# A change to a kernel

A Trainium2 kernel in Tile for eight cores. Each change is traced through the code before it is run; then its result is given, and at the end why.

## The inputs

From the reference program:

~~~python
D_MODEL = 2048
BATCH = 1
SEQ = 256
DEPTH = 2
N_MIXERS = 2
N_META = 16
FNET_GROUPS = 8
SSD_EXPAND = 2
D_INNER = SSD_EXPAND * D_MODEL
SSD_HEAD_DIM = 64
SSD_HEADS = D_INNER // SSD_HEAD_DIM
SSD_GROUPS = 8
SSD_STATE = 128
CONV_WIDTH = 5
CHUNK = 256
GN = SSD_GROUPS * SSD_STATE
CONV_DIM = D_INNER + 2 * GN
D_IN_PROJ = D_INNER + CONV_DIM + 2 * SSD_HEADS
D_FF = (((8 * D_MODEL + 2) // 3 + 255) // 256) * 256
N_FNET = (DEPTH + 1) // 2
N_SSD = DEPTH // 2
EPS = 1e-6
kernel_name = "hybrid_fnet_ssd_meta_encoder"
_drawn_inputs = setup_float32
def setup_float32(seed: int = 0) -> dict:
    key = jax.random.key(0)
    ks = jax.random.split(key, 18)
    f32 = jnp.float32
    nrm = lambda k, shape, s: jax.random.normal(k, shape, f32) * s
    dt0 = jnp.exp(jax.random.uniform(ks[9], (N_SSD, 2, SSD_HEADS), f32, math.log(1e-3), math.log(1e-1)))
    return {
        "x": nrm(ks[0], (BATCH, SEQ, D_MODEL), 1.0),
        "meta_tokens": nrm(ks[1], (N_META, D_MODEL), 1.0),
        "norm_mix_w": 1.0 + nrm(ks[2], (DEPTH, D_MODEL), 0.02),
        "norm_ffn_w": 1.0 + nrm(ks[3], (DEPTH, D_MODEL), 0.02),
        "norm_final_w": 1.0 + nrm(ks[4], (D_MODEL,), 0.02),
        "fnet_w_out": nrm(ks[5], (N_FNET, D_MODEL, D_MODEL), D_MODEL ** -0.5),
        "ssd_w_in": nrm(ks[6], (N_SSD, D_MODEL, D_IN_PROJ), D_MODEL ** -0.5),
        "ssd_conv_w": nrm(ks[7], (N_SSD, CONV_WIDTH, CONV_DIM), CONV_WIDTH ** -0.5),
        "ssd_conv_b": nrm(ks[8], (N_SSD, CONV_DIM), 0.01),
        "ssd_dt_bias": dt0 + jnp.log(-jnp.expm1(-dt0)),
        "ssd_a_log": jnp.log(jax.random.uniform(ks[10], (N_SSD, 2, SSD_HEADS), f32, 1.0, 16.0)),
        "ssd_d": 1.0 + nrm(ks[11], (N_SSD, SSD_HEADS), 0.02),
        "ssd_norm_w": 1.0 + nrm(ks[12], (N_SSD, D_INNER), 0.02),
        "ssd_w_out": nrm(ks[13], (N_SSD, D_INNER, D_MODEL), D_INNER ** -0.5),
        "ffn_w_gate": nrm(ks[14], (DEPTH, D_MODEL, D_FF), D_MODEL ** -0.5),
        "ffn_w_up": nrm(ks[15], (DEPTH, D_MODEL, D_FF), D_MODEL ** -0.5),
        "ffn_w_down": nrm(ks[16], (DEPTH, D_FF, D_MODEL), D_FF ** -0.5),
    }
def setup_float32(seed=0):
    import zlib
    import numpy as np
    out = dict(_drawn_inputs(seed))
    spreads = {}
    factors = {'norm_ffn_w': 3.086,
     'norm_final_w': 2.862,
     'ssd_conv_b': 5.805,
     'ssd_d': 8.0,
     'ssd_norm_w': 4.537}
    for name, (base, spread) in spreads.items():
        noise = np.random.default_rng([zlib.crc32(name.encode()), seed]).standard_normal(out[name].shape)
        drawn = base * np.exp(spread * noise) if base else spread * noise
        out[name] = __import__('jax').numpy.asarray(drawn.astype(out[name].dtype))
    for name, factor in factors.items():
        out[name] = (out[name] * factor).astype(out[name].dtype)
    return out
def setup_inputs():
    return {k: jnp.asarray(v).astype(jnp.bfloat16) for k, v in setup_float32(0).items()}
~~~

## The kernel

This version passes the check below.

~~~python
import math
import ml_dtypes
import numpy as np
import concourse.tile as tile
from concourse import mybir
from concourse.bass import ds
ALL = ("core_a", "core_b", "hbm")
BF = mybir.dt.bfloat16
F32 = mybir.dt.float32
I32 = mybir.dt.int32
ACT = mybir.ActivationFunctionType
ALU = mybir.AluOpType
GROUPS = [list(range(8))]
EPS = 1e-6
NM = 16
TA = 144
TB = 128
L = 272
SQ_D = math.sqrt(2048.0)
SQ_G = math.sqrt(512.0)
WINDOW = 3
PIECES = ((0, 192), (192, 64))
def input_shard_spec():
    return {
        "norm_mix_w": (None, ALL),
        "norm_ffn_w": (None, ALL),
        "norm_final_w": (ALL,),
        "fnet_w_out": (None, None, ALL),
        "ssd_dt_bias": (None, None, ALL),
        "ssd_a_log": (None, None, ALL),
        "ssd_d": (None, ALL),
        "ssd_norm_w": (None, ALL),
        "ssd_w_out": (None, None, ALL),
        "ffn_w_gate": (None, None, ALL),
        "ffn_w_up": (None, None, ALL),
        "ffn_w_down": (None, None, ALL),
    }
def _tables():
    bf = ml_dtypes.bfloat16
    i = np.arange(128)[:, None]
    j = np.arange(128)[None, :]
    tri = np.stack([i == j, i > j, i < j, i <= j, i >= j, i + j == 127], 1).astype(np.float32)
    d = np.arange(256)
    ang = 2 * np.pi * ((d[:, None] * d[None, :129]) % 256) / 256
    cs = np.concatenate([np.cos(ang), np.sin(ang)], 1) / 16.0
    cs = cs.reshape(2, 128, 258).transpose(1, 0, 2)
    t = np.arange(L)
    ang = 2 * np.pi * ((t[:, None] * t[None, :]) % L) / L
    dl = np.stack([np.cos(ang), -np.sin(ang)], 1) / math.sqrt(L)
    dlm = dl[:NM]
    dlr = dl[NM:].reshape(2, 128, 2, L).transpose(1, 0, 2, 3)
    sel = (np.arange(24)[:, None] % 3 == np.arange(3)[None, :]).astype(np.float32)
    c = lambda a: np.ascontiguousarray(a).astype(bf)
    return c(tri), c(cs), c(dlm), c(dlr), sel
def kernel(tc, ins, outs):
    nc = tc.nc
    E = mybir.EngineType
    with (
        tc.sbuf_pool(name="sb", bufs=1) as sb,
        tc.sbuf_pool(name="tmp", bufs=2) as tmp,
        tc.psum_pool(name="psum", bufs=7) as psum,
        tc.psum_pool(name="psz", bufs=1) as psz,
        tc.manual_schedule(engines={E.PE, E.Activation, E.DVE, E.Pool, E.SP}),
    ):
        _body(tc, nc, ins, outs, sb, tmp, psum, psz)
def _body(tc, nc, ins, outs, sb, tmp, psum, psz):
    out = outs[0]
    mm = nc.tensor.matmul
    vec = nc.vector
    act = nc.scalar
    def ps(name="ps"):
        return psum.tile([128, 512], F32, name="ps", tag="ps")
    def bc_mid(ap, n):
        return ap.unsqueeze(1).to_broadcast([ap.shape[0], n, ap.shape[1]])
    def bc_in(ap, n):
        return ap.unsqueeze(2).to_broadcast([ap.shape[0], ap.shape[1], n])
    names = ("tri_tab", "cs_tab", "dlm_tab", "dlr_tab", "sel_tab")
    tri_d, cs_d, dlm_d, dlr_d, sel_d = (nc.inline_tensor(a, name=n) for a, n in zip(_tables(), names))
    chain = []
    def after(i, other):
        tc.add_manual_dep(
            i.ins, other.ins.name,
            mybir.DependencyInfo(mybir.DependencyClass.Sync, mybir.DependencyReason.DATA),
            reason="exchange first")
    def load(dst, src, throttle=True):
        i = nc.sync.dma_start(out=dst, in_=src)
        if throttle:
            if len(chain) >= WINDOW:
                tc.add_manual_dep(
                    i.ins, chain[-WINDOW].ins.name,
                    mybir.DependencyInfo(mybir.DependencyClass.Sync, mybir.DependencyReason.DATA),
                    reason="few loads in flight")
            chain.append(i)
        return i
    pid = nc.sync.snap(nc.sync.partition_id())
    x = ins["x"]
    meta = ins["meta_tokens"]
    ph = [tc.sbuf_pool(name=f"phase{i}", bufs=1, reuse_waits="tile") for i in range(3)]
    p0 = ph[0].__enter__()
    xg = p0.tile([128, 2, 256], BF, name="xg")
    xgm = p0.tile([NM, 256], BF, name="xgm")
    tri = sb.tile([128, 6, 128], BF, name="tri")
    cst = p0.tile([128, 2, 258], BF, name="cst")
    sel = sb.tile([24, 3], F32, name="sel")
    alog = sb.tile([128, 16], BF, name="alog")
    vr = p0.tile([6, 256], BF, name="vr")
    nc.sync.dma_start(out=xg[:], in_=x[0, :, ds(pid * 256, 256)].rearrange("(t p) d -> p t d", p=128))
    act.dma_start(out=tri[:], in_=tri_d[:])
    nc.sync.dma_start(out=xgm[:], in_=meta[:, ds(pid * 256, 256)])
    act.dma_start(out=vr[0:2, :], in_=ins["norm_mix_w"][:, :])
    act.dma_start(out=vr[2:4, :], in_=ins["norm_ffn_w"][:, :])
    dlm = p0.tile([128, 3, L], BF, name="dlm")
    dlr = p0.tile([128, 2, 3, L], BF, name="dlr")
    wo0 = p0.tile([128, 16, 256], BF, name="wo0")
    wo0_d = ins["fnet_w_out"][0].rearrange("(k p) n -> p k n", p=128)
    load(wo0[:, 0:8], wo0_d[:, 0:8])
    nc.sync.dma_start(out=cst[:], in_=cs_d[:])
    nc.sync.dma_start(out=sel[:], in_=sel_d[:])
    act.dma_start(out=vr[4:6, :], in_=ins["ssd_norm_w"][0, :].rearrange("(r c) -> r c", r=2))
    nc.sync.dma_start(out=dlr[:, :, 0:2], in_=dlr_d[:])
    nc.gpsimd.memset(dlm[:], 0.0)
    nc.sync.dma_start(out=dlm[0:NM, 0:2], in_=dlm_d[:])
    act.dma_start(out=alog[:], in_=ins["ssd_a_log"][0, :, :].flatten().partition_broadcast(128))
    gate_t, up_t, down_t = {}, {}, {}
    BLK = ((0, 384), (384, 320))
    def load_gu(l):
        for t, nm in ((gate_t, "gate"), (up_t, "up")):
            t[l] = [[sb.tile([128, 4, n], BF, name=f"{nm}{b}{q}") for q in range(4)] for b, (_, n) in enumerate(BLK)]
        for b, (c0, n) in enumerate(BLK):
            for tl, nm in ((gate_t, "ffn_w_gate"), (up_t, "ffn_w_up")):
                for q in range(4):
                    yield load(tl[l][b][q][:], ins[nm][l, q * 512:(q + 1) * 512, c0:c0 + n].rearrange("(k p) n -> p k n", p=128))
    def load_down(l, first=None):
        w = ins["ffn_w_down"][l].rearrange("(r x) n -> x r n", r=8)
        if l == 0:
            down_t[l] = [sb.tile([128, 8, 256], BF, name=f"down{q}") for q in range(6)]
        else:
            down_t[l] = [sb.tile([128, 8, 256], BF, name="down1", tag=f"wx{q}") for q in range(6)]
        for q in range(6):
            n = 128 if q < 5 else 64
            i = load(down_t[l][q][:n], w[q * 128:q * 128 + n])
            if first is not None and q == 0:
                after(i, first)
    gu0 = load_gu(0)
    def load_first(first):
        after(load(wo0[:, 8:16], wo0_d[:, 8:16]), first)
        for _ in range(3):
            next(gu0)
        for (o, n, c0) in ((0, 512, pid * 512), (512, 128, 4096 + pid * 128), (640, 128, 5120 + pid * 128)):
            load(cw[0:5, o:o + n], cwd[0, :, ds(c0, n)], False)
            load(cw[5:6, o:o + n], cbd[:, ds(c0, n)], False)
        load(dtb[:], ins["ssd_dt_bias"][0, :, :].flatten().partition_broadcast(128), False)
        load(dsk[:], ins["ssd_d"][0, :].partition_broadcast(128), False)
    def load_next(n, first):
        after(next(gu0), first)
        for _ in range(n - 1):
            next(gu0)
    cwd = ins["ssd_conv_w"]
    cbd = ins["ssd_conv_b"]
    cw = sb.tile([6, 768], BF, name="cw")
    dtb = sb.tile([128, 16], BF, name="dtb")
    dsk = sb.tile([128, 8], BF, name="dsk")
    w_in = ins["ssd_w_in"]
    wz = sb.tile([128, 16, 512], BF, name="wz")
    wx = [sb.tile([128, 4, 512], BF, name=f"wx{q}", tag=f"wx{q}") for q in range(4)]
    wbc = [sb.tile([128, 16, 128], BF, name=f"wbc{q}", tag=f"wx{4 + q}") for q in range(2)]
    wdt = sb.tile([128, 2, 128], BF, name="wdt")
    def cols(c0, n, q=0, rows=2048):
        r = w_in[0, q * rows:(q + 1) * rows, ds(c0, n)]
        return r.rearrange("(k p) n -> p k n", p=128)
    def load_rest(first):
        load_next(7, first)
        for _ in gu0:
            pass
        load_down(0)
        load(wdt[:], w_in[0, ds(pid * 256, 256), 10240:10368].rearrange("(k p) n -> p k n", p=128))
        for i in range(2):
            load(wbc[i][:], cols(8192 + i * 1024 + pid * 128, 128))
    def load_x(first):
        for q in range(4):
            i = load(wx[q][:], cols(4096 + pid * 512, 512, q, 512))
            if q == 0:
                after(i, first)
    def load_z(first):
        for q in range(4):
            i = load(wz[:, q * 4:(q + 1) * 4], cols(pid * 512, 512, q, 512))
            if q == 0:
                after(i, first)
    ident = tri[:, 0, :]
    tgt, tlt, tle, tge = (tri[:, 1 + k, :] for k in range(4))
    onec = sb.tile([128, 128], BF, name="onec")
    vec.memset(onec[:], 1.0)
    epsc = sb.tile([128, 1], F32, name="epsc")
    vec.memset(epsc[:], EPS)
    epsd = sb.tile([128, 1], F32, name="epsd")
    vec.memset(epsd[:], 2048 * EPS)
    warm0 = sb.tile([128, 1], F32, name="warm0")
    act.activation(warm0[:], epsc[:], ACT.Sqrt)
    onesf = sb.tile([128, 128], F32, name="onesf")
    vec.memset(onesf[:], 1.0)
    oner = sb.tile([1, L], BF, name="oner")
    vec.memset(oner[:], 1.0)
    onem = sb.tile([128, NM], BF, name="onem")
    vec.memset(onem[:], 1.0)
    idle = sb.tile([128, 128], BF, name="idle")
    vec.memset(idle[:], 0.0)
    def warm(n):
        p = psz.tile([128, 512], F32, name="pz")
        for k in range(4 * n):
            mm(p[:, 0:128], idle[:], idle[:], start=True, stop=True)
    xbuf = sb.tile([128, 16 * L], BF, name="xbuf")
    ybuf = sb.tile([128, 4096], BF, name="ybuf")
    wzf = wz[:].rearrange("p k n -> p (k n)")
    f_in = [xbuf[:, 16 * o:16 * (o + T)].rearrange("p (r a t) -> p r a t", r=8, a=2) for o, T in ((0, TA), (TA, TB))]
    gt_in = [b[:, 0:4096].rearrange("p (c r j t) -> p c r j t", c=2, r=8, j=2) for b in (xbuf, ybuf)]
    def hid_in(region, o, b, T):
        n = (3, 2, 1)[b]
        return region[:, o:o + 8 * n * T].rearrange("p (r q t) -> p r q t", r=8, q=n)
    hin = {
        (0, 0): [hid_in(ybuf, 0, 0, TA), hid_in(xbuf, 0, 1, TA), hid_in(wzf, 0, 2, TA)],
        (0, 1): [hid_in(wzf, 1152, 0, TB), hid_in(wzf, 4224, 1, TB), hid_in(wzf, 6272, 2, TB)],
        (1, 0): [hid_in(wzf, 0, 0, TB), hid_in(wzf, 3072, 1, TB), hid_in(wzf, 5120, 2, TB)],
        (1, 1): [hid_in(xbuf, 0, 0, TB), hid_in(wzf, 6144, 1, TB), hid_in(xbuf, 3072, 2, TB)],
    }
    hall_t = [sb.tile([128, 8 * 2 * TA], BF, name=f"hall{i}") for i in range(2)]
    hall = [t[:, 0:16 * T].rearrange("p (r a t) -> p r a t", r=8, a=2) for t, T in zip(hall_t, (TA, TB))]
    fin = [[t[:, 8 * o:8 * (o + n + 1)].rearrange("p (r c) -> p r c", r=8) for o, n in ((0, 192), (193, 64))] for t in hall_t]
    ss8_t = [sb.tile([128, T], F32, name=f"ss8_{i}") for i, T in enumerate((TA, TB))]
    ss8 = {(s, i): ss8_t[i] for s in range(3) for i in range(2)}
    for t in ss8_t:
        vec.memset(t[:], 0.0)
    ssx = sb.tile([24, 128], F32, name="ssx")
    dtx = [sb.tile([128, T], F32, name=f"dtx{i}") for i, T in enumerate((TA, TB))]
    shared = [t[:] for t in (xbuf, ybuf, wz, *hall_t, *ss8_t, ssx, *dtx)]
    with tc.collective(replica_groups=GROUPS, shared_outs=shared, sems=37) as cc:
        sems = iter(cc.sems)
        def exchange(dst, src, **pattern):
            s = next(sems)
            n = cc.remote_dma_broadcast_einops(dst, src, remote_sem=s, **pattern)
            cc.wait_inc(s, n, acquire=[dst])
        def rsqrt(x_ap, shape, name):
            y = sb.tile(shape, F32, name="nw_y", tag=name)
            a = tmp.tile(shape, F32, name="nw_a", tag=f"nwa{shape[1]}")
            b = tmp.tile(shape, F32, name="nw_b", tag=f"nwb{shape[1]}")
            vec.tensor_scalar(y[:].bitcast(I32), x_ap.bitcast(I32), scalar1=-0.5, scalar2=1597463007.0, op0=ALU.mult, op1=ALU.add)
            for _ in range(2):
                vec.scalar_tensor_tensor(a[:], y[:], -0.5, y[:], op0=ALU.mult, op1=ALU.mult)
                vec.tensor_tensor(b[:], a[:], x_ap, op=ALU.mult)
                vec.scalar_tensor_tensor(y[:], b[:], 1.5, y[:], op0=ALU.add, op1=ALU.mult)
            return y
        warm(6)
        hres = sb.tile([128, 2, L], F32, name="hres")
        hT = p0.tile([128, 2, L], BF, name="hT")
        pts = []
        for a in range(2):
            pt = psum.tile([128, L], BF, name="ps", tag="ps")
            nc.tensor.transpose(pt[:, 0:NM], xgm[:, a * 128:(a + 1) * 128], ident[0:NM, 0:NM])
            for t in range(2):
                nc.tensor.transpose(pt[:, NM + t * 128:NM + (t + 1) * 128], xg[:, t, a * 128:(a + 1) * 128], ident)
            pts.append(pt)
        vp = psum.tile([128, 2, 8], BF, name="ps", tag="ps")
        for a in range(2):
            nc.tensor.transpose(vp[:, a, 0:6], vr[:, a * 128:(a + 1) * 128], ident[0:6, 0:6])
        identf = sb.tile([128, 128], F32, name="identf")
        vec.tensor_copy(identf[:], ident)
        ss0 = sb.tile([128, 3], F32, name="ss0")
        vec.memset(ss0[:], 1.0)
        junk = p0.tile([128, 2, 256], BF, name="junk")
        vec.scalar_tensor_tensor(junk[:, 0], xg[:, 0], 1.0, xg[:, 0], op0=ALU.mult, op1=ALU.mult, accum_out=ss0[:, 0:1])
        vec.scalar_tensor_tensor(junk[:NM, 0], xgm[:], 1.0, xgm[:], op0=ALU.mult, op1=ALU.mult, accum_out=ss0[:NM, 2:3])
        vec.scalar_tensor_tensor(junk[:, 1], xg[:, 1], 1.0, xg[:, 1], op0=ALU.mult, op1=ALU.mult, accum_out=ss0[:, 1:2])
        p = ps()
        nc.tensor.transpose(p[:3, 0:128], ss0[:], identf[:])
        ss0r = sb.tile([3, 128], F32, name="ss0r")
        load_first(vec.tensor_copy(ss0r[:], p[:3, 0:128]))
        exchange(ssx[:], ss0r[:], repeat="R p t -> S (R p) t")
        nc.gpsimd.tensor_scalar(dlr[:, :, 2], dlr[:, :, 1], scalar1=-1.0, scalar2=None, op0=ALU.mult)
        nc.gpsimd.tensor_scalar(dlm[0:NM, 2], dlm[0:NM, 1], scalar1=-1.0, scalar2=None, op0=ALU.mult)
        wv = sb.tile([128, 2, 8], F32, name="wv")
        vec.tensor_scalar(wv[:, :, 0:4], vp[:, :, 0:4], scalar1=SQ_D, scalar2=None, op0=ALU.mult)
        vec.tensor_copy(wv[:, :, 4:6], vp[:, :, 4:6])
        for a in range(2):
            vec.tensor_scalar(hT[:, a, :], pts[a][:], scalar1=wv[:, a, 0:1], scalar2=None, op0=ALU.mult)
            act.copy(hres[:, a, :], pts[a][:])
        warm(2)
        pf = {}
        for (i, n, o, c) in ((0, 128, NM, 0), (1, 128, NM + 128, 1), (2, 128, 0, 2)):
            p = pf[i] = ps()
            for a in range(2):
                mm(p[:n, 0:258], hT[:, a, o:o + n], cst[:, a, :], start=a == 0, stop=a == 1)
        p = ps()
        mm(p[:, 0:3], ssx[:], sel[:], start=True, stop=True)
        warm(3)
        r0 = sb.tile([128, 3], F32, name="r0")
        act.activation(r0[:], p[:, 0:3], ACT.Sqrt, bias=epsd[:])
        vec.reciprocal(r0[:], r0[:])
        toks = ((0, 128, NM, 0), (1, 128, NM + 128, 1), (2, 128, 0, 2))
        psb = p0.tile([128, 3, 258], BF, name="psb")
        for (i, n, o, c) in toks:
            p = pf[i]
            if i == 1:
                act.mul(psb[:n, i, :], p[:n, 0:258], r0[:n, c:c + 1])
            else:
                vec.tensor_scalar(psb[:n, i, :], p[:n, 0:258], scalar1=r0[:n, c:c + 1], scalar2=None, op0=ALU.mult)
        fT = p0.tile([128, 2, L], BF, name="fT")
        nega = sb.tile([128, 16], F32, name="nega")
        steps = [(i, n, c) for (i, n, o, _) in toks for c in range(2)]
        for (h, c0, T) in ((0, 0, TA), (1, TA, TB)):
            for a in range(2):
                p = ps()
                for k, (i, n, c) in enumerate(steps):
                    s = c * (1 + a)
                    tab = dlm[:, s, c0:c0 + T] if i == 2 else dlr[:, i, s, c0:c0 + T]
                    mm(p[:, 0:T], psb[:n, i, c * 129 + a:c * 129 + a + 128], tab, start=k == 0, stop=k == len(steps) - 1)
                last = (vec.tensor_copy if a else act.copy)(fT[:, a, c0:c0 + T], p[:, 0:T])
            exchange(f_in[h], fT[:, :, c0:c0 + T], repeat="R p a t -> S p R a t")
        load_next(2, last)
        wo0r = p0.tile([128, 8, 256], BF, name="wo0r")
        for g in range(4):
            p = ps()
            for j in range(2):
                mm(p[:, j * 256:(j + 1) * 256], tri[:, 5, :], wo0[:, 4 * g + 2 * j + 1, :], start=True, stop=True)
            (act.copy if g % 2 else vec.tensor_copy)(wo0r[:, 2 * g:2 * g + 2].rearrange("p j n -> p (j n)"), p[:])
        warm(5)
        act.activation(nega[:], alog[:], ACT.Exp)
        def run(gen):
            for _ in gen:
                pass
        hb_t = [sb.tile([128, 2, T], BF, name=f"hb{i}") for i, T in enumerate((TA, TB))]
        sr_t = [sb.tile([1, T], F32, name=f"sr{i}") for i, T in enumerate((TA, TB))]
        sq_t = {}
        def receive_down(i, c0, T, wcol, rb):
            terms = hid_terms(0, i)
            hb = hb_t[i]
            sq = sq_t[i] = tmp.tile([128, 2, TA], BF, name="sq")
            for a in range(2):
                p = ps()
                for k, (q, r, n, h) in enumerate(terms):
                    if k == 24:
                        yield
                    mm(p[:, 0:T], down_t[0][q][:n, r, a * 128:(a + 1) * 128], h[:n], start=k == 0, stop=k == len(terms) - 1)
                t3 = tmp.tile([128, TA], F32, name="t3", bufs=1)
                h = hres[:, a, c0:c0 + T]
                vec.tensor_tensor(t3[:, :T], p[:, 0:T], rb[:, :T], op=ALU.mult)
                vec.tensor_tensor(h, h, t3[:, :T], op=ALU.add)
                last = vec.tensor_scalar(hb[:, a, :T], h, scalar1=wv[:, a, wcol:wcol + 1], scalar2=None, op0=ALU.mult)
                act.activation(sq[:, a, :T], h, ACT.Square)
                yield last
            exchange(hall[i][:, :, :, :T], hb[:, :, :T], repeat="R p a t -> S p R a t")
            yield last
        def receive_pe(i, c0, T, wcol, terms, hooks=None):
            pa = [ps(), ps()]
            seen = [0, 0]
            for j, (a, w, r) in enumerate(terms):
                if hooks and j in hooks:
                    hooks[j]()
                seen[a] += 1
                mm(pa[a][:, 0:T], w, r, start=seen[a] == 1, stop=seen[a] == len(terms) // 2)
            hb = hb_t[i]
            sq = sq_t[i] = tmp.tile([128, 2, TA], BF, name="sq")
            for a in range(2):
                h = hres[:, a, c0:c0 + T]
                vec.tensor_tensor(h, h, pa[a][:, 0:T], op=ALU.add)
                if a:
                    last = vec.tensor_scalar(hb[:, 1, :T], h, scalar1=wv[:, 1, wcol:wcol + 1], scalar2=None, op0=ALU.mult)
                else:
                    act.mul(hb[:, 0, :T], h, wv[:, 0, wcol:wcol + 1])
            exchange(hall[i][:, :, :, :T], hb[:, :, :T], repeat="R p a t -> S p R a t")
            act.activation(sq[:, :, :T], hres[:, :, c0:c0 + T], ACT.Square)
            return last
        def fourier_out(i, T):
            return [(a, (wo0r[:, k // 2] if k % 2 else wo0[:, k])[:, a * 128:(a + 1) * 128], f_in[i][:, k // 2, k % 2, :]) for a in range(2) for k in range(16)]
        def send_ss(s, i, T):
            sq, sr = sq_t[i], sr_t[i]
            p = ps()
            for a in range(2):
                mm(p[:, 0:T], onec[:], sq[:, a, :T], start=a == 0, stop=a == 1)
            last = vec.tensor_copy(sr[:, :T], p[0:1, 0:T])
            exchange(ss8[s, i][0:8, :T], sr[:, :T], repeat="R p t -> S (R p) t")
            return last
        selx = sb.tile([128, 16], F32, name="selx")
        vec.reduce_sum(selx[:], ident.rearrange("p (r x) -> p x r", x=16), axis=mybir.AxisListType.X)
        wds = sb.tile([128, 2, 128], BF, name="wds")
        def sort_dt():
            for a in range(2):
                vec.tensor_copy(wds[:, a, :].rearrange("p (s d c) -> p s d c", d=2, s=8), wdt[:, a, :].rearrange("p (d s c) -> p s d c", d=2, s=8))
        def send_dt(i, T):
            p = ps()
            for a in range(2):
                mm(p[:, 0:T], wds[:, a, :], hb_t[i][:, a, :T], start=a == 0, stop=a == 1)
            q = tmp.tile([128, TA], F32, name="dtp", bufs=1)
            act.copy(q[:, :T], p[:, 0:T])
            exchange(dtx[i][:], q[:, :T], rearrange="R (S x) t -> S (R x) t")
        def norm_rows(s, i, T):
            p = ps()
            mm(p[:, 0:T], onesf[:], ss8[s, i][:, :T], start=True, stop=True)
            xr = tmp.tile([128, T], F32, name="xr", tag=f"xr{T}")
            vec.tensor_scalar(xr[:], p[:, 0:T], scalar1=2048 * EPS, scalar2=None, op0=ALU.add)
            return rsqrt(xr[:], [128, T], f"rbc{s % 2}_{i}")
        def norm_cols(s, specs, name):
            p = ps()
            xr = tmp.tile([128, len(specs)], F32, name="xc", tag=f"xc{len(specs)}")
            vec.memset(xr[:], 1.0)
            for c, (i, o, n) in enumerate(specs):
                mm(p[:n, c:c + 1], ss8[s, i][:, o:o + n], onesf[:, 0:1], start=True, stop=True)
            for c, (i, o, n) in enumerate(specs):
                vec.tensor_scalar(xr[:n, c:c + 1], p[:n, c:c + 1], scalar1=2048 * EPS, scalar2=None, op0=ALU.add)
            return rsqrt(xr[:], [128, len(specs)], name)
        hid_t = [sb.tile([128, 6, T], BF, name=f"hid{i}") for i, T in enumerate((TA, TB))]
        def hid_terms(l, i):
            return [(q, r, 128 if q < 5 else 64, hin[l, i][q // 3 if q < 5 else 2][:, r, q % 3 if q < 5 else 0, :])
                    for q in range(6) for r in range(8)]
        def send_hid(l, i, T, b):
            n = 128 if b < 2 else 64
            exchange(hin[l, i][b][:n], hid_t[i][:n, (0, 3, 5)[b]:(3, 5, 6)[b], :T], repeat="R p q t -> S p R q t")
        def gate_up(l, i, T, rbc):
            gt, ut = gate_t[l], up_t[l]
            rhs = [hall[i][:, k // 2, k % 2, :T] for k in range(16)]
            hid = hid_t[i]
            def block(w, c0, n, dst):
                for k in range(16):
                    mm(dst, w[k // 4][:, k % 4, c0:c0 + n], rhs[k], start=k == 0, stop=k == 15)
            rb = None
            for (b, n) in ((0, 3), (1, 2)):
                pg = ps()
                for j in range(n):
                    block(gt[b], j * 128, 128, pg[:, j * T:(j + 1) * T])
                pu = ps()
                for j in range(n):
                    block(ut[b], j * 128, 128, pu[:, j * T:(j + 1) * T])
                if rb is None:
                    rb = rbc()
                g = tmp.tile([128, 3, TA], BF, name="g")
                s = tmp.tile([128, 3, TA], BF, name="s")
                vec.tensor_tensor(g[:, :n, :T], pg[:, 0:n * T].rearrange("p (m t) -> p m t", t=T), bc_mid(rb[:, :T], n), op=ALU.mult)
                act.activation(s[:, :n, :T], g[:, :n, :T], ACT.Silu)
                vec.tensor_tensor(hid[:, 3 * b:3 * b + n, :T], s[:, :n, :T], pu[:, 0:n * T].rearrange("p (m t) -> p m t", t=T), op=ALU.mult)
                send_hid(l, i, T, b)
                yield
            pm = ps()
            for k in range(16):
                mm(pm[0:64, 0:T], gt[1][k // 4][:, k % 4, 256:320], rhs[k], start=k == 0, stop=k == 15)
                mm(pm[64:128, 0:T], ut[1][k // 4][:, k % 4, 256:320], rhs[k], start=k == 0, stop=k == 15)
            g = tmp.tile([128, 3, TA], BF, name="g")
            s = tmp.tile([128, 3, TA], BF, name="s")
            vec.tensor_tensor(g[0:64, 0, :T], pm[0:64, 0:T], rb[0:64, :T], op=ALU.mult)
            act.activation(s[0:64, 0, :T], g[0:64, 0, :T], ACT.Silu)
            vec.tensor_tensor(hid[0:64, 5, :T], s[0:64, 0, :T], pm[64:128, 0:T], op=ALU.mult)
            send_hid(l, i, T, 2)
            yield
        halves = ((0, 0, TA), (1, TA, TB))
        pas = [receive_pe(i, c0, T, 2, fourier_out(i, T)) for (i, c0, T) in halves]
        ph[0].__exit__(None, None, None)
        p1 = ph[1].__enter__()
        load_rest(pas[0])
        send_ss(0, 0, TA)
        warm(1)
        rbc0 = {}
        def rb0(i):
            if i not in rbc0:
                rbc0[i] = norm_rows(0, i, (TA, TB)[i])
            return rbc0[i]
        cwT = p1.tile([128, 6, 8], F32, name="cwT")
        dgt = [p1.tile([128, 512], BF, name=f"dg{n}", tag=n) for n in ("xfd0", "xbd1", "xd00", "xd01", "xm1")]
        pe_tiles = (4, 5, 0, 3)
        def dg(j, k):
            n = pe_tiles.index(j) * 5 + k
            return dgt[n // 4][:, n % 4 * 128:(n % 4 + 1) * 128]
        dskip = p1.tile([128, 8, 128], BF, name="dskip")
        def taps():
            cwp = psum.tile([128, 6, 8], BF, name="ps", tag="ps")
            for j in range(6):
                nc.tensor.transpose(cwp[:, j, 0:6], cw[:, j * 128:(j + 1) * 128], ident[0:6, 0:6])
            vec.tensor_copy(cwT[:, :, 0:6], cwp[:, :, 0:6])
            vec.tensor_tensor(dskip[:], bc_mid(ident, 8), bc_in(dsk[:], 128), op=ALU.mult)
            for j in pe_tiles:
                yield
                for k in range(5):
                    vec.tensor_scalar(dg(j, k), ident, scalar1=cwT[:, j, k:k + 1], scalar2=None, op0=ALU.mult)
        ub = p1.tile([128, 6, L + 4], BF, name="ub")
        vec.memset(ub[:, :, 0:2], 0.0)
        vec.memset(ub[:, :, L + 2:L + 4], 0.0)
        dtall = p1.tile([128, 3, 16], F32, name="dtall")
        vec.memset(dtall[:], 0.0)
        vec.tensor_scalar(nega[:], nega[:], scalar1=-1.0, scalar2=None, op0=ALU.mult)
        szs = [p1.tile([128, 512], BF, name=f"sz{t}") for t in range(2)]
        rcol = {}
        def first_norm():
            send_ss(0, 1, TB)
            return rb0(0)
        ga = gate_up(0, 0, TA, first_norm)
        gb = gate_up(0, 1, TB, lambda: rb0(1))
        next(ga)
        tp = taps()
        next(gb)
        next(ga)
        next(tp)
        next(tp)
        next(ga)
        next(tp)
        next(tp)
        next(gb)
        run(tp)
        run(gb)
        for last in receive_down(0, 0, TA, 1, rb0(0)):
            pass
        load_x(last)
        rd = receive_down(1, TA, TB, 1, rb0(1))
        next(rd)
        sort_dt()
        send_ss(1, 0, TA)
        send_dt(0, TA)
        for last in rd:
            pass
        load_z(last)
        def proj_dt(i, specs, norm):
            pd = []
            for (slot, o, n, c) in specs:
                p = ps()
                pd.append(p)
                mm(p[:n, 0:16], dtx[i][:, o:o + n], selx[:], start=True, stop=True)
            rcol[i] = norm()
            for p, (slot, o, n, c) in zip(pd, specs):
                vec.scalar_tensor_tensor(dtall[:n, slot, :], p[:n, 0:16], rcol[i][:n, c:c + 1], dtb[:n, :], op0=ALU.mult, op1=ALU.add)
        acc = {j: p1.tile([128, L], F32, name=f"acc{j}", tag=t) for j, t in ((1, "xd10"), (2, "xd11"))}
        xsT = p1.tile([128, 4, L], BF, name="xsT")
        bcT = p1.tile([128, 2, L], BF, name="bcT")
        def conv_dve(tiles):
            for k in range(5):
                for j in tiles:
                    d, u, w = acc[j][:], ub[:, j, k:k + L], cwT[:, j, k:k + 1]
                    if k == 0:
                        vec.tensor_scalar(d, u, scalar1=w, scalar2=None, op0=ALU.mult)
                    else:
                        vec.scalar_tensor_tensor(d, u, w, d, op0=ALU.mult, op1=ALU.add)
        def conv_pe(j):
            p = ps()
            for k in range(5):
                mm(p[:, 0:L], dg(j, k), ub[:, j, k:k + L], start=k == 0, stop=k == 4)
            acc[j] = p[:, 0:L]
        def conv_silu(j):
            o = bcT[:, j - 4, :] if j >= 4 else xsT[:, j, :]
            act.activation(o, acc[j][:] if j in (1, 2) else acc[j], ACT.Silu, bias=cwT[:, j, 5:6])
        def proj_x(i, T, c0, rbc):
            for grp in ((4, 5), (0, 1), (2, 3)):
                p = ps()
                for j, m in enumerate(grp):
                    for k in range(16):
                        w = wbc[m - 4][:, k, :] if m >= 4 else wx[k // 4][:, k % 4, m * 128:(m + 1) * 128]
                        mm(p[:, j * T:(j + 1) * T], w, hall[i][:, k // 2, k % 2, :T], start=k == 0, stop=k == 15)
                if grp[0] == 4:
                    yield
                    rb = rbc()
                pv = p[:, 0:2 * T].rearrange("p (m t) -> p m t", t=T)
                vec.tensor_tensor(ub[:, grp[0]:grp[0] + 2, 2 + c0:2 + c0 + T], pv, bc_mid(rb[:, :T], 2), op=ALU.mult)
                yield
        def proj_z(i, o):
            p = ps() if i else psz.tile([128, 512], F32, name="pz")
            for k in range(16):
                if k and k % 4 == 0:
                    yield
                mm(p[:], hall[i][:, k // 2, k % 2, o:o + 128], wz[:, k, :], start=k == 0, stop=k == 15)
            yield p
        def silu_z(i, c, p):
            act.activation(szs[i][:], p[:], ACT.Silu, scale=rcol[i][:, c:c + 1])
        dts = p1.tile([128, 3, 16], F32, name="dts")
        aa = p1.tile([128, 3, 16], BF, name="aa")
        af = lambda t, n=128: aa[:n, t, 0:8]
        ab = lambda t, n=128: aa[:n, t, 8:16]
        dem = p1.tile([NM, 16], F32, name="dem")
        dec = p1.tile([128, 40], F32, name="dec")
        ddm = p1.tile([NM, 16], F32, name="ddm")
        dd = p1.tile([128, 16], F32, name="dd")
        et = {}
        def steps(lo, hi):
            act.activation(dts[:, lo:hi], dtall[:, lo:hi], ACT.Softplus)
            vec.tensor_tensor(aa[:, lo:hi], dts[:, lo:hi], bc_mid(nega[:], hi - lo), op=ALU.mult)
        def build_R(t):
            for d, e in ((0, nc.gpsimd), (1, vec)):
                r = et[t, d] = p1.tile([128, 8, 128], BF, name=f"e{t}{d}")
                e.tensor_tensor(r[:], bc_mid((tle, tge)[d], 8), bc_in((af, ab)[d](1 + t), 128), op=ALU.mult)
        def decays(t):
            p = ps()
            if t == 0:
                mm(p[:, 0:8], tgt, af(1), start=True, stop=True)
                mm(p[:, 8:16], tle, af(1), start=True, stop=True)
                mm(p[:, 16:24], tge, ab(1), start=True, stop=True)
                mm(p[:NM, 24:32], tgt[:NM, :NM], af(0, NM), start=True, stop=True)
                mm(p[:NM, 32:40], tgt[:NM, :NM], af(0, NM), start=True, stop=False)
                mm(p[:NM, 32:40], onem[:], af(1), start=False, stop=True)
                act.activation(dec[:, 0:24], p[:, 0:24], ACT.Exp)
                act.activation(dem[:], p[:NM, 24:40], ACT.Exp)
                vec.tensor_tensor(ddm[:, 0:8], dem[:, 0:8], dts[:NM, 0, 0:8], op=ALU.mult)
                vec.tensor_tensor(ddm[:, 8:16], dem[:, 8:16], dts[:NM, 0, 0:8], op=ALU.mult)
                vec.tensor_tensor(dd[:, 0:8], dec[:, 0:8], dts[:, 1, 0:8], op=ALU.mult)
            else:
                mm(p[:, 0:8], tlt, ab(2), start=True, stop=True)
                mm(p[:, 8:16], tle, af(2), start=True, stop=True)
                act.activation(dec[:, 24:40], p[:, 0:16], ACT.Exp)
                vec.tensor_tensor(dd[:, 8:16], dec[:, 24:32], dts[:, 2, 8:16], op=ALU.mult)
        def decay_matrices(t):
            for d in (1, 0):
                e = et[t, d]
                for hh in range(2):
                    p = ps()
                    mm(p[:], (tgt, tlt)[d], e[:, hh * 4:(hh + 1) * 4, :].rearrange("p h l -> p (h l)"), start=True, stop=True)
                    act.activation(e[:, hh * 4:(hh + 1) * 4, :].rearrange("p h l -> p (h l)"), p[:], ACT.Exp)
        gu1 = load_gu(1)
        for _ in range(8):
            next(gu1)
        wo1 = [sb.tile([128, 8, 256], BF, name="wo1", tag=f"down{q}") for q in range(4)]
        for q in range(4):
            load(wo1[q][:], ins["ssd_w_out"][0, q * 1024:(q + 1) * 1024, :].rearrange("(k p) n -> p k n", p=128))
        run(gu1)
        gx = proj_x(0, TA, 0, lambda: norm_rows(1, 0, TA))
        next(gx)
        proj_dt(0, ((1, NM, 128, 0), (0, 0, NM, 1)), lambda: norm_cols(1, ((0, NM, 128), (0, 0, NM)), "rcol0"))
        send_ss(1, 1, TB)
        send_dt(1, TB)
        steps(0, 2)
        build_R(0)
        run(gx)
        decays(0)
        decay_matrices(0)
        proj_dt(1, ((2, 0, 128, 0),), lambda: norm_cols(1, ((1, 0, 128),), "rcol1"))
        steps(2, 3)
        build_R(1)
        gx = proj_x(1, TB, TA, lambda: norm_rows(1, 1, TB))
        next(gx)
        next(gx)
        decays(1)
        run(gx)
        decay_matrices(1)
        conv_dve((1, 2))
        for j in pe_tiles:
            conv_pe(j)
        pz0 = proj_z(0, NM)
        next(pz0)
        next(pz0)
        xs = p1.tile([128, 3, 512], BF, name="xs")
        def x_tokens(slot, o, n):
            p = psum.tile([128, 512], BF, name="ps", tag="ps")
            for j in range(4):
                nc.tensor.transpose(p[:n, j * 128:(j + 1) * 128], xsT[:, j, o:o + n], ident)
            act.copy(xs[:n, slot, :], p[:n, :])
        def hp(ap):
            return ap.rearrange("p (h q) -> p h q", q=64)
        def scaled(name, slot, n, col, e=vec):
            o = p1.tile([128, 512], BF, name=name, tag=name)
            e.tensor_tensor(hp(o[:n, :]), hp(xs[:n, slot, :]), bc_in(col, 64), op=ALU.mult)
            return o
        btk = p1.tile([128, 3, 128], BF, name="btk")
        cbm = p1.tile([128, 2, 2, 128], BF, name="cbm")
        xd, st = {}, {}
        cbp = {}
        def masked_cb(t):
            p = cbp[t]
            for d in range(2):
                vec.tensor_tensor(cbm[:, t, d, :], p[:, 0:128], (tle, tge)[d], op=ALU.mult)
            for d in range(2):
                yield
                vec.tensor_tensor(et[t, d][:], et[t, d][:], bc_mid(cbm[:, t, d, :], 8), op=ALU.mult)
        def state(name, terms):
            p = ps()
            for k, (slot, n, xx) in enumerate(terms):
                mm(p[:], btk[:n, slot, :], xx[:n, :], start=k == 0, stop=k == len(terms) - 1)
            s = st[name] = p1.tile([128, 512], BF, name=f"st{name}")
            act.copy(s[:], p[:])
        def xdt(t):
            for d in range(2):
                xd[t, d] = scaled(f"xd{t}{d}", 1 + t, 128, dts[:, 1 + t, d * 8:(d + 1) * 8])
        for j in (4, 5, 0, 1, 2, 3):
            conv_silu(j)
        bp = psum.tile([128, 3, 128], BF, name="ps", tag="ps")
        nc.tensor.transpose(bp[:NM, 0, :], bcT[:, 0, 0:NM], ident)
        for t in range(2):
            nc.tensor.transpose(bp[:, 1 + t, :], bcT[:, 0, NM + t * 128:NM + (t + 1) * 128], ident)
        for t in range(2):
            p = cbp[t] = ps()
            sl = slice(NM + t * 128, NM + (t + 1) * 128)
            mm(p[:, 0:128], bcT[:, 0, sl], bcT[:, 1, sl], start=True, stop=True)
        act.copy(btk[:NM, 0, :], bp[:NM, 0, :])
        act.copy(btk[:, 1:3, :], bp[:, 1:3, :])
        next(pz0)
        x_tokens(0, 0, NM)
        x_tokens(2, NM + 128, 128)
        x_tokens(1, NM, 128)
        for pz0 in pz0:
            pass
        silu_z(0, 0, pz0)
        xfm0 = scaled("xm0", 0, NM, ddm[:, 0:8], nc.gpsimd)
        xfm1 = scaled("xm1", 0, NM, ddm[:, 8:16], nc.gpsimd)
        run(masked_cb(0))
        xbd1 = scaled("xbd1", 2, 128, dd[:, 8:16])
        z1 = proj_z(1, 0)
        xfd0 = scaled("xfd0", 1, 128, dd[:, 0:8], nc.gpsimd)
        next(z1)
        state("m", ((0, NM, xfm0),))
        state("b", ((2, 128, xbd1),))
        xdt(0)
        warmq = p1.tile([128, 1], F32, name="warmq")
        def table(f):
            act.activation(warmq[:], epsc[:], f)
        def offs(t):
            off = (("m", 8), ("b", 16)) if t == 0 else (("0", 32),)
            sl = slice(NM + t * 128, NM + (t + 1) * 128)
            scal = []
            for (nm, c) in off:
                po = ps()
                mm(po[:], bcT[:, 1, sl], st[nm][:], start=True, stop=True)
                so = tmp.tile([128, 512], BF, name=f"so{nm}", bufs=1)
                vec.tensor_tensor(hp(so[:]), hp(po[:]), bc_in(dec[:, c:c + 8], 64), op=ALU.mult)
                scal.append(so)
            return scal
        def gated(t, scal):
            py = ps()
            for h in range(8):
                mm(py[:, h * 64:(h + 1) * 64], dskip[:, h, :], xs[:, 1 + t, h * 64:(h + 1) * 64], start=h == 0, stop=False)
            for h in range(8):
                for d in range(2):
                    mm(py[:, h * 64:(h + 1) * 64], et[t, d][:, h, :], xd[t, d][:, h * 64:(h + 1) * 64], start=False, stop=False)
            for k, so in enumerate(scal):
                mm(py[:], ident, so[:], start=False, stop=k == len(scal) - 1)
            g = tmp.tile([128, 512], BF, name="gg", tag=f"gg{t}", bufs=1)
            vec.tensor_tensor(g[:], py[:], szs[t][:], op=ALU.mult)
            ssg = p1.tile([128, 1], F32, name=f"ssg{t}")
            act.activation(scal[0][:], g[:], ACT.Square, accum_out=ssg[:])
            return g, ssg
        def group_norm(t, ssg):
            rg = p1.tile([128, 1], F32, name=f"rg{t}")
            act.activation(rg[:], ssg[:], ACT.Sqrt, bias=epsc[:], scale=1.0 / 512)
            vec.reciprocal(rg[:], rg[:])
            dgr = tmp.tile([128, 128], BF, name="dgr")
            vec.tensor_scalar(dgr[:], ident, scalar1=rg[:], scalar2=None, op0=ALU.mult)
            return dgr
        def transposed(t, g, dgr):
            gT = p1.tile([128, 4, 128], BF, name=f"gT{t}", tag=f"xd{t}0")
            pg = ps()
            for j in range(4):
                mm(pg[:, j * 128:(j + 1) * 128], g[:, j * 128:(j + 1) * 128], dgr[:], start=True, stop=True)
            pv = pg[:].rearrange("p (j t) -> p j t", j=4)
            vec.tensor_tensor(gT[:, 0:2, :], pv[:, 0:2], wv[:, 0:2, 4:5].to_broadcast([128, 2, 128]), op=ALU.mult)
            exchange(gt_in[t][:, 0], gT[:, 0:2], repeat="R p j t -> S p R j t")
            for j in range(2):
                act.mul(gT[:, 2 + j, :], pv[:, 2 + j], wv[:, j, 5:6])
            exchange(gt_in[t][:, 1], gT[:, 2:4], repeat="R p j t -> S p R j t")
        def ssd_out(t):
            return [(a, wo1[(4 * r + j) // 8][:, (4 * r + j) % 8, a * 128:(a + 1) * 128], gt_in[t][:, j // 2, r, j % 2, :])
                    for c in range(2) for a in range(2) for r in range(8) for j in (2 * c, 2 * c + 1)]
        so0 = offs(0)
        table(ACT.Sqrt)
        g0, ssg0 = gated(0, so0)
        mcb = masked_cb(1)
        next(mcb)
        next(mcb)
        next(z1)
        dgr0 = group_norm(0, ssg0)
        table(ACT.Silu)
        next(z1)
        transposed(0, g0, dgr0)
        run(mcb)
        state("0", ((0, NM, xfm1), (1, 128, xfd0)))
        xdt(1)
        for pz1 in z1:
            pass
        silu_z(1, 0, pz1)
        table(ACT.Sqrt)
        so1 = offs(1)
        g1, ssg1 = gated(1, so1)
        dgr1 = group_norm(1, ssg1)
        def second():
            transposed(1, g1, dgr1)
        receive_pe(0, NM, 128, 3, ssd_out(0), {32: second})
        send_ss(2, 0, 128)
        load_down(1, receive_pe(1, NM + 128, 128, 3, ssd_out(1)))
        rb2 = {}
        def rbc2(t):
            if t not in rb2:
                rb2[t] = norm_rows(2, t, 128)
            return rb2[t]
        ph[1].__exit__(None, None, None)
        p2 = ph[2].__enter__()
        wfin = p2.tile([128, 256], BF, name="wfin")
        load(wfin[:], ins["norm_final_w"][:].partition_broadcast(128), False)
        h3 = [p2.tile([128, 256], F32, name=f"h3_{t}") for t in range(2)]
        fsrc = [[p2.tile([128, n + 1], BF, name=f"fsrc{t}{n}") for n in (192, 64)] for t in range(2)]
        def residual_tokens(t):
            p = ps()
            for a in range(2):
                nc.tensor.transpose(p[:, a * 128:(a + 1) * 128], hres[:, a, NM + t * 128:NM + (t + 1) * 128], identf[:])
            vec.tensor_copy(h3[t][:], p[:, 0:256])
        def last_down(t, hook=None):
            terms = hid_terms(1, t)
            for k, (o, w) in enumerate(PIECES):
                p = ps()
                for j, (q, r, n, hd) in enumerate(terms):
                    mm(p[:, 0:w], hd[:n], down_t[1][q][:n, r, o:o + w], start=j == 0, stop=j == len(terms) - 1)
                if hook is not None and k == 0:
                    hook()
                h = h3[t][:, o:o + w]
                src = fsrc[t][k]
                vec.scalar_tensor_tensor(h, p[:, 0:w], rcol2[:, t:t + 1], h, op0=ALU.mult, op1=ALU.add)
                jk = tmp.tile([128, 192], BF, name="jk")
                with nc.allow_low_precision(reason="a partial sum of 64 to 192 squares"):
                    act.activation(jk[:, 0:w], h, ACT.Square, accum_out=src[:, w:w + 1])
                vec.tensor_tensor(src[:, 0:w], h, wfin[:, o:o + w], op=ALU.mult)
                exchange(fin[t][k], src[:], repeat="R p c -> S p R c")
                yield
        def last_norm(t):
            sy = tmp.tile([128, 2], F32, name="sy")
            rf = tmp.tile([128, 1], F32, name="rf")
            vec.reduce_sum(sy[:, 0:1], fin[t][0][:, :, 192:193], axis=mybir.AxisListType.XY)
            vec.tensor_scalar(sy[:, 0:1], sy[:, 0:1], scalar1=1.0 / 2048, scalar2=EPS, op0=ALU.mult, op1=ALU.add)
            vec.reduce_sum(sy[:, 1:2], fin[t][1][:, :, 64:65], axis=mybir.AxisListType.XY)
            act.activation(rf[:], sy[:, 1:2], ACT.Sqrt, bias=sy[:, 0:1], scale=1.0 / 2048)
            vec.reciprocal(rf[:], rf[:])
            ot = p2.tile([128, 8, 256], BF, name=f"ot{t}")
            for c, q in enumerate((nc.sync, act)):
                r = slice(c * 4, c * 4 + 4)
                vec.tensor_scalar(ot[:, r, 0:192], fin[t][0][:, r, 0:192], scalar1=rf[:], scalar2=None, op0=ALU.mult)
                if c:
                    act.mul(ot[:, r, 192:256], fin[t][1][:, r, 0:64], rf[:])
                else:
                    vec.tensor_scalar(ot[:, r, 192:256], fin[t][1][:, r, 0:64], scalar1=rf[:], scalar2=None, op0=ALU.mult)
                q.dma_start(out=out[0, t * 128:(t + 1) * 128, c * 1024:(c + 1) * 1024], in_=ot[:, r].rearrange("p r c -> p (r c)"))
        ga = gate_up(1, 0, 128, lambda: rbc2(0))
        gb = gate_up(1, 1, 128, lambda: rbc2(1))
        next(ga)
        send_ss(2, 1, 128)
        next(ga)
        next(ga)
        next(gb)
        rcol2 = norm_cols(2, ((0, 0, 128), (1, 0, 128)), "rcol2")
        residual_tokens(0)
        residual_tokens(1)
        run(gb)
        act.activation(warm0[:], epsc[:], ACT.Sqrt)
        run(last_down(0))
        run(last_down(1, lambda: last_norm(0)))
        last_norm(1)
        ph[2].__exit__(None, None, None)
~~~

## The check

Each version is built for the chip and then run in the instruction-level simulator with its race detector on. The run must end, and the outputs must be finite and agree with the reference within bounds. A version can fail by a data race, a semaphore race, a deadlock, NaN or inf, wrong values, a read of memory that it has not written, or a refusal by the build. The simulator fills memory that was never written with NaN and refuses most reads of bytes that still belong to an earlier tile. Tile gives a tile its slot at its first write; tiles of one tag take their slots in the order in which the code first writes them, while other ready work may be reordered; a deadlock over slots is found when the kernel is built.

## Change 1, to the kernel above

~~~diff
--- before.py
+++ after.py
@@ -136,11 +136,12 @@
             down_t[l] = [sb.tile([128, 8, 256], BF, name=f"down{q}") for q in range(6)]
         else:
             down_t[l] = [sb.tile([128, 8, 256], BF, name="down1", tag=f"wx{q}") for q in range(6)]
-        for q in range(6):
-            n = 128 if q < 5 else 64
-            i = load(down_t[l][q][:n], w[q * 128:q * 128 + n])
+        for q in range(5):
+            i = load(down_t[l][q][:], w[q * 128:q * 128 + 128])
             if first is not None and q == 0:
                 after(i, first)
+        for h in range(2):
+            load(down_t[l][5][h * 64:h * 64 + 64, 0:4], w[640:704, h:8:2])
     gu0 = load_gu(0)
     def load_first(first):
         after(load(wo0[:, 8:16], wo0_d[:, 8:16]), first)
@@ -333,12 +334,20 @@
             terms = hid_terms(0, i)
             hb = hb_t[i]
             sq = sq_t[i] = tmp.tile([128, 2, TA], BF, name="sq")
+            pa = [ps(), ps()]
             for a in range(2):
-                p = ps()
-                for k, (q, r, n, h) in enumerate(terms):
+                p, c = pa[a], slice(a * 128, (a + 1) * 128)
+                for k, (w, h) in enumerate(terms):
                     if k == 24:
                         yield
-                    mm(p[:, 0:T], down_t[0][q][:n, r, a * 128:(a + 1) * 128], h[:n], start=k == 0, stop=k == len(terms) - 1)
+                    mm(p[:, 0:T], w[:, c], h, start=a == 0 and k == 0, stop=a == 1 and k == len(terms) - 1)
+                if a == 0:
+                    for k, pair in enumerate(zip(hid_tail(0, i, 0), hid_tail(0, i, 1))):
+                        for x in range(2):
+                            for h in range(2):
+                                w, m = pair[h]
+                                o = x ^ h
+                                mm(pa[o][:, 0:T], w[:, o * 128:(o + 1) * 128], m, start=o == 1 and k == 0 and x == 0, stop=o == 0 and k == 3 and x == 1)
                 t3 = tmp.tile([128, TA], F32, name="t3", bufs=1)
                 h = hres[:, a, c0:c0 + T]
                 vec.tensor_tensor(t3[:, :T], p[:, 0:T], rb[:, :T], op=ALU.mult)
@@ -408,11 +417,12 @@
             return rsqrt(xr[:], [128, len(specs)], name)
         hid_t = [sb.tile([128, 6, T], BF, name=f"hid{i}") for i, T in enumerate((TA, TB))]
         def hid_terms(l, i):
-            return [(q, r, 128 if q < 5 else 64, hin[l, i][q // 3 if q < 5 else 2][:, r, q % 3 if q < 5 else 0, :])
-                    for q in range(6) for r in range(8)]
+            return [(down_t[l][q][:, r], hin[l, i][q // 3][:, r, q % 3, :]) for q in range(5) for r in range(8)]
+        def hid_tail(l, i, h):
+            c = slice(h * 64, h * 64 + 64)
+            return [(down_t[l][5][c, r], hin[l, i][2][c, 2 * r + h, 0, :]) for r in range(4)]
         def send_hid(l, i, T, b):
-            n = 128 if b < 2 else 64
-            exchange(hin[l, i][b][:n], hid_t[i][:n, (0, 3, 5)[b]:(3, 5, 6)[b], :T], repeat="R p q t -> S p R q t")
+            exchange(hin[l, i][b], hid_t[i][:, (0, 3, 5)[b]:(3, 5, 6)[b], :T], repeat="R p q t -> S p R q t")
         def gate_up(l, i, T, rbc):
             gt, ut = gate_t[l], up_t[l]
             rhs = [hall[i][:, k // 2, k % 2, :T] for k in range(16)]
@@ -445,7 +455,8 @@
             s = tmp.tile([128, 3, TA], BF, name="s")
             vec.tensor_tensor(g[0:64, 0, :T], pm[0:64, 0:T], rb[0:64, :T], op=ALU.mult)
             act.activation(s[0:64, 0, :T], g[0:64, 0, :T], ACT.Silu)
-            vec.tensor_tensor(hid[0:64, 5, :T], s[0:64, 0, :T], pm[64:128, 0:T], op=ALU.mult)
+            for h in (0, 64):
+                vec.tensor_tensor(hid[h:h + 64, 5, :T], s[0:64, 0, :T], pm[64:128, 0:T], op=ALU.mult)
             send_hid(l, i, T, 2)
             yield
         halves = ((0, 0, TA), (1, TA, TB))
@@ -792,13 +803,24 @@
         def last_down(t, hook=None):
             terms = hid_terms(1, t)
             for k, (o, w) in enumerate(PIECES):
+                c = slice(o, o + w)
+                low, high = hid_tail(1, t, 0), hid_tail(1, t, 1)
                 p = ps()
-                for j, (q, r, n, hd) in enumerate(terms):
-                    mm(p[:, 0:w], hd[:n], down_t[1][q][:n, r, o:o + w], start=j == 0, stop=j == len(terms) - 1)
+                if k == 0:
+                    p2 = ps()
+                    seq = [(p, x) for x in terms]
+                    for x, y in zip(low, high):
+                        seq += [(p, x), (p2, y)]
+                else:
+                    seq = [(p, x) for x in low + terms + high]
+                for j, (d, (wt, hd)) in enumerate(seq):
+                    mm(d[:, 0:w], hd, wt[:, c], start=j == 0 or (d is not p and j == len(terms) + 1), stop=j >= len(seq) - (2 if k == 0 else 1))
                 if hook is not None and k == 0:
                     hook()
                 h = h3[t][:, o:o + w]
                 src = fsrc[t][k]
+                if k == 0:
+                    vec.scalar_tensor_tensor(h, p2[:, 0:w], rcol2[:, t:t + 1], h, op0=ALU.mult, op1=ALU.add)
                 vec.scalar_tensor_tensor(h, p[:, 0:w], rcol2[:, t:t + 1], h, op0=ALU.mult, op1=ALU.add)
                 jk = tmp.tile([128, 192], BF, name="jk")
                 with nc.allow_low_precision(reason="a partial sum of 64 to 192 squares"):
~~~

### Trace

1. The hunks, in order.
 - `load_down`: slots q 0..4 load whole. Slot 5 gets two loads, partitions 0..63 and 64..127, columns `0:4`, from `w[640:704, h:8:2]`. Tags `down5` and `wx5`, and the load chain grows by one.
 - `receive_down`: two PSUM tiles `pa`, 40 full terms per half, plus 16 tail matmuls of K=64 during a=0.
 - `hid_terms`, `hid_tail`, `send_hid`: new operand lists, and the third exchange covers 128 partitions.
 - `gate_up`: block 5 of `hid` is written twice, to partitions 0..63 and 64..127.
 - `last_down`: tail matmuls at K=64, a second PSUM tile `p2` for the first piece, one more vector add.

2. Do the tail loads match the tail operands? D_FF is 5632, so `(r x)` with r=8 gives x=704, and 640:704 is 64 rows. `h:8:2` gives four ranks: 0,2,4,6 for h=0 and 1,3,5,7 for h=1. `hid_tail` pairs `down_t[l][5][c, r]` with `hin[l, i][2][c, 2 * r + h, 0, :]`. For r=0, h=1 that is rank 1; for r=3, h=1 it is rank 7. The same 64 hidden rows sit at both partition ranges. All eight ranks are covered once, and columns 4..7 of slot 5 are never read. Values agree.

3. Who writes `hin[..][2]` at partitions 64..127? `exchange(hin[l, i][b], hid_t[i][:, ...])` sends 128 partitions, and `for h in (0, 64)` fills both halves of `hid[:, 5]` first. The vector instruction has one SBUF input (`s[0:64]`) and one PSUM input (`pm[64:128]`), so the two-SBUF-input quadrant condition does not arise. Output at partition 64 is a quadrant start. Never-written bytes are closed by `hid[h:h + 64, 5, :T]`.

4. Could the taller exchange overwrite live bytes? For l=0, i=0 the region is `wzf` 0..1152, and the next begins at 1152. For l=1, i=1 it is `xbuf` 3072..4096, where `gt_in[0]` was held. Peers send it after `hall[1]` has arrived from every core, which each core sends after its matmuls over `gt_in`. The lower 64 partitions of that matmul stream end with the upper ones, so the upper half adds no new ordering need. The `wz` load comes after the reads, through `load_z(last)`. Closed.

5. The extra load and the slots. `wx5` holds `wbc[1]`, 16×128×2 = 4096 bytes; `down1` is 8×256×2 = 4096. The two writes to slot 5 are disjoint partitions. `after(i, first)` still goes on q=0. The chain only waits on loads issued earlier, so no cycle is added.

6. PSUM flags in `receive_down`. `pa[0]` starts at a=0, k=0. Full terms 0..39 accumulate with a `yield` at 24. Then the tail runs; for k=0:
 - x=0, h=0: low rows into `pa[0]`, start False.
 - x=0, h=1: high rows into `pa[1]`, start True (o=1, k=0, x=0).
 - x=1, h=0: low rows into `pa[1]`, start False.
 - x=1, h=1: high rows into `pa[0]`, start False.
 At k=3 the x=1, h=1 matmul stops `pa[0]`. In a=1, start is False throughout and stop falls on term 39. Each bank is cleared once, by its first write, and the output column halves match `o`. Arithmetic in program order is right.

7. Is program order enough for those tail matmuls? Low operands lie at partitions 0..63 and high ones at 64..127, so they use different row groups of the array. The Trainium skill on TensorE says that matmuls on distinct row groups run concurrently, with starts about 4 ns apart; starts and ends are in order, but they overlap. The skill on PSUM says different row tiles may not access one bank at the same time, that software must see to it, and that such writes raise a collision or give silently wrong sums.
 The stream is low→0, high→1, low→1, high→0, low→0, high→1, and so on. Within each x the two banks differ. Across x they do not: `high→pa[1]` is followed at once by `low→pa[1]`, and `high→pa[0]` by the next k's `low→pa[0]`.

8. Does anything hold the second of such a pair? Low→`pa[1]` must share rows 0..63 with the earlier low→`pa[0]`, so it can begin when that one has streamed its 144 columns. High→`pa[1]` began slightly after that low matmul, so it is still streaming its last columns when low→`pa[1]` enters. They have no row group in common, both are TensorE instructions, and no semaphore stands between them. Tile gives these two TensorE instructions on one bank queue order only, which is not enough across row tiles. The overlap is short but unordered; it recurs at k=0 between x=0 and x=1, at each k boundary, and through k=3: seven such adjacencies per call, in both calls. For k=0 the case includes the starting write of `pa[1]` and the first accumulation on it, so order matters for the value too.

9. Is the transition to full terms a like problem? The last tail matmul is high→`pa[0]`; the next is a full K=128 term into `pa[1]`, which uses all rows and so must follow both row halves. The same holds for term 39 into the first low matmul. Closed.

10. `last_down`, piece 0: `seq` has 40 + 8 = 48 entries. Index 40 is low→p, 41 is high→p2 with start (`j == len(terms) + 1`), and 46 and 47 carry the stops. Low always goes to p and high always to p2, so each row tile has its own bank. Piece 1 runs `low + terms + high` in one bank, with the 40 full-row terms between the two row tiles. Both partial sums of piece 0 are added into `h` with the same `rcol2` scale, in place and in vector order under Tile. The local name `p2` hides the pool only inside `last_down`, which makes no pool tile.

11. PSUM slots: `pa` holds two of seven slots across the yield at k=24, while `send_ss` and `send_dt` use one each. `pa[1]` is first written only in the tail, later than theirs. No shortage is visible.

12. Weighing: loads, exchange coverage, flags and slots close. The `o = x ^ h` order puts high and low row tiles back to back on one bank with nothing but queue order. It is met in the first `receive_down`, before any output. Whether the detector counts so short an overlap is the one uncertainty. The forecast is an unordered pair of PSUM writes, reported as a data race.

Verdict before the run: it fails with a data race (chance of passing: 30 in 100).

### Result

The version failed with a data race.

~~~text
concourse.bass_interp.WorkerRaceCondition: Worker process crashed during simulation: 1 (exit code 1), 3 (exit code 1), 4 (exit code 1), 5 (exit code 1), 6 (exit code 1), 7 (exit code 1), 8 (exit code 1)
Worker 1 raised bass_rust.PsumBankConflict: PSUM bank conflict (core 0): PE WRITE(ps_1038) and the earlier PE WRITE(ps_1038) both use PSUM bank 6, partitions 0-31, and nothing orders them: the earlier instruction is PE instruction #1232 and engine PE is only synchronized with PE instructions through #956. PSUM collision: two Tensor Engine matmuls from different row tiles (stationary operands at SBUF partitions 64 and 0, tiling mode 64x128) write the same PSUM bank quadrant (partitions 0-127 and 0-127) without ordering. The PE array runs different row tiles of one tiling mode concurrently; on t [cut]
Prior Instruction I-1080 :  PE Matmult wait:S[DVE_88]>=61 out=[dt.float32@ps_1038_set:[[512, 128], [1, 144]]] in=[dt.bfloat16@wz_139_set+524432:[[8192, 64], [1, 144]], dt.bfloat16@down5_498_set+131200:[[2048, 64], [1, 128]]] start_tensor_calc=True stop_tensor_calc=False tile_size=(64, 128) tile_position=(64, 0) ldweights=False  layer=timed_kernel
Current Instruction I-1081 :  PE Matmult out=[dt.float32@ps_1038_set:[[512, 128], [1, 144]]] in=[dt.bfloat16@wz_139_set:[[8192, 64], [1, 144]], dt.bfloat16@down5_498_set+128:[[2048, 64], [1, 128]]] start_tensor_calc=False stop_tensor_calc=False tile_size=(64, 128) tile_position=(0, 0) ldweights=False  layer=timed_kernel
Prior Instruction Traceback:
File "kernel.py", line 65, in kernel
_body(tc, nc, ins, outs, sb, tmp, psum, psz)
File "kernel.py", line 516, in _body
for last in receive_down(0, 0, TA, 1, rb0(0)):
File "kernel.py", line 350, in receive_down
mm(pa[o][:, 0:T], w[:, o * 128:(o + 1) * 128], m, start=o == 1 and k == 0 and
~~~

## Why change 1 failed

Another version passed the same check. Against the failing version (the hunks that bear on the fault; 3 others are left out):

~~~diff
--- before.py
+++ after.py
@@ -334,20 +336,12 @@
             terms = hid_terms(0, i)
             hb = hb_t[i]
             sq = sq_t[i] = tmp.tile([128, 2, TA], BF, name="sq")
-            pa = [ps(), ps()]
             for a in range(2):
-                p, c = pa[a], slice(a * 128, (a + 1) * 128)
-                for k, (w, h) in enumerate(terms):
+                p = ps()
+                for k, (q, r, n, h) in enumerate(terms):
                     if k == 24:
                         yield
-                    mm(p[:, 0:T], w[:, c], h, start=a == 0 and k == 0, stop=a == 1 and k == len(terms) - 1)
-                if a == 0:
-                    for k, pair in enumerate(zip(hid_tail(0, i, 0), hid_tail(0, i, 1))):
-                        for x in range(2):
-                            for h in range(2):
-                                w, m = pair[h]
-                                o = x ^ h
-                                mm(pa[o][:, 0:T], w[:, o * 128:(o + 1) * 128], m, start=o == 1 and k == 0 and x == 0, stop=o == 0 and k == 3 and x == 1)
+                    mm(p[:, 0:T], down_t[0][q][:n, r, a * 128:(a + 1) * 128], h[:n], start=k == 0, stop=k == len(terms) - 1)
                 t3 = tmp.tile([128, TA], F32, name="t3", bufs=1)
                 h = hres[:, a, c0:c0 + T]
                 vec.tensor_tensor(t3[:, :T], p[:, 0:T], rb[:, :T], op=ALU.mult)
@@ -417,12 +411,14 @@
             return rsqrt(xr[:], [128, len(specs)], name)
         hid_t = [sb.tile([128, 6, T], BF, name=f"hid{i}") for i, T in enumerate((TA, TB))]
         def hid_terms(l, i):
-            return [(down_t[l][q][:, r], hin[l, i][q // 3][:, r, q % 3, :]) for q in range(5) for r in range(8)]
-        def hid_tail(l, i, h):
+            return [(q, r, 128 if q < 5 else 64, hin[l, i][q // 3 if q < 5 else 2][:, r, q % 3 if q < 5 else 0, :])
+                    for q in range(6) for r in range(8)]
+        def hid_tail(h, i):
             c = slice(h * 64, h * 64 + 64)
-            return [(down_t[l][5][c, r], hin[l, i][2][c, 2 * r + h, 0, :]) for r in range(4)]
+            return [(down_t[1][5][c, r], hin[1, i][2][c, 2 * r + h, 0, :]) for r in range(4)]
         def send_hid(l, i, T, b):
-            exchange(hin[l, i][b], hid_t[i][:, (0, 3, 5)[b]:(3, 5, 6)[b], :T], repeat="R p q t -> S p R q t")
+            n = 128 if l or b < 2 else 64
+            exchange(hin[l, i][b][:n], hid_t[i][:n, (0, 3, 5)[b]:(3, 5, 6)[b], :T], repeat="R p q t -> S p R q t")
         def gate_up(l, i, T, rbc):
             gt, ut = gate_t[l], up_t[l]
             rhs = [hall[i][:, k // 2, k % 2, :T] for k in range(16)]
~~~

The Trainium skill on PSUM decides it: different row tiles may not write one PSUM bank at once, and software must keep them apart. The message reports such a pair with nothing ordering it. Tile gives these two TensorE instructions only queue order.

`hid_tail` places h=0 operands at partitions 0..63 and h=1 operands at 64..127, so K=64 matmuls alternate between two row tiles. With `o = x ^ h`, the order is low→`pa[0]`, high→`pa[1]`, low→`pa[1]`, high→`pa[0]`. At k=0, I-1080 is high→`pa[1]`: `tile_position=(64, 0)`, start True, `down5` offset 131200 = 64×2048+128. I-1081 is low→`pa[1]`: `tile_position=(0, 0)`, offset 128, no wait. Both write `ps_1038` in bank 6, and neither shares a row group with the other. The traceback names the first call, `receive_down(0, 0, TA, 1, rb0(0))`.

The first hunk shown removes the two-tile tail from `receive_down`; the second's `hid_terms` restores the slot-5 terms, read as `[:n]` with n=64. Only rows 0..63 then form a K=64 tile there, as in the first kernel. That is a cure.

A chip is at risk too where the two overlap: the PSUM page records status 1004 from four fp32 columns per matmul, and these write 144.

The trace in hindsight. Steps 7 and 8 decided it: they name high→`pa[1]` followed by low→`pa[1]` at k=0, the very pair reported. The seven adjacencies recount as four within k and three between.

Step 11 is false: "`pa` holds two of seven slots across the yield at k=24". A slot is taken at first write, and at the a=0 yield, where `send_ss` and `send_dt` run, only `pa[0]` has been written: one slot.

Step 9's "uses all rows and so must follow both row halves" rests on inference. The result settles step 12's doubt whether the checker counts the overlap. Step 10's one-bank second piece was not reached, since the run stopped in the first `receive_down`.

To carry over. When a K=64 contraction is split over partitions 0..63 and 64..127, list the matmuls in issue order with row tile and PSUM bank, and check that no two from different row tiles, neighbours or not, write the same bank quadrant with nothing ordering them.
